# A change to a kernel

A Trainium2 kernel in raw Bass. Each change is traced through the code before it is run; then its result is given, and at the end why.

## The inputs

From the reference program:

~~~python
D_MODEL = 1024
BATCH = 1
SEQ = 256
DEPTH = 1
HEAD_DIM = 64
D_MIX = D_MODEL
MOBA_HEADS = (D_MIX // 2) // HEAD_DIM
NSA_HEADS = (D_MIX // 2) // HEAD_DIM
NSA_KV_GROUPS = 2
MOBA_BLOCK = 256
MOBA_TOPK = 3
MOBA_QCHUNK = 32
NSA_CMP_LEN = 32
NSA_CMP_STRIDE = 16
NSA_CMP_HIDDEN = 256
NSA_SLC_BLOCK = 64
NSA_SLC_TOPN = 16
NSA_WINDOW = 512
NSA_QCHUNK = 64
NSA_N_GATES = 3
REL_BUCKETS = 32
REL_MAX_EXACT = REL_BUCKETS // 2
REL_MAX_DIST = 128
N_BIAS_HEADS = MOBA_HEADS + NSA_HEADS
D_FF = 2816
RMS_EPS = 1e-6
PROJ_SIZES = (MOBA_HEADS * HEAD_DIM,) * 3 + (NSA_HEADS * HEAD_DIM,) + (NSA_KV_GROUPS * HEAD_DIM,) * 6 + (NSA_HEADS * NSA_N_GATES,)
D_IN_PROJ = sum(PROJ_SIZES)
PROJ_SPLITS = tuple(int(s) for s in np.cumsum(PROJ_SIZES)[:-1])
DEPTH_2 = 2
CHUNK = 64
N_MEM = 256
MIX_WIDTH = (D_MODEL * 3) // 4
N_MIX_HEADS = MIX_WIDTH // HEAD_DIM
MEM_WIDTH = D_MODEL - MIX_WIDTH
N_MEM_HEADS = MEM_WIDTH // HEAD_DIM
DECAY_LORA = 64
AAA_LORA = 64
GATE_LORA = 128
def setup_inputs(seed=0):
    out = dict(first_inputs(seed))
    for name, value in second_inputs(seed + 1).items():
        if name != "x":
            out[name + "_2"] = value
    return out
def setup_inputs(seed=0):
    import zlib
    import numpy as np
    out = dict(_drawn_inputs(seed))
    spreads = {}
    factors = {'norm_mix': 2.929,
     'cmp_pos_k': 4.331,
     'norm_ffn2': 2.804,
     'rwkv_w_up_2': 8.0,
     'rwkv_k_k_2': 4.895,
     'rwkv_k_a_2': 2.915,
     'rwkv_lnx_g_2': 8.0,
     'rwkv_lnx_b_2': 8.0}
    for name, (base, spread) in spreads.items():
        noise = np.random.default_rng([zlib.crc32(name.encode()), seed]).standard_normal(out[name].shape)
        drawn = base * np.exp(spread * noise) if base else spread * noise
        out[name] = __import__('jax').numpy.asarray(drawn.astype(out[name].dtype))
    for name, factor in factors.items():
        out[name] = (out[name] * factor).astype(out[name].dtype)
    return out
~~~

## The kernel

This version passes the check below. Parts that the changes do not touch are left out, as marked.

~~~python
import math
from contextlib import ExitStack
import numpy as np
import concourse.bass as bass
from concourse import mybir
F32 = mybir.dt.float32
F32R = mybir.dt.float32r
ALU = mybir.AluOpType
ACT = mybir.ActivationFunctionType
AX = mybir.AxisListType
NT = 256
DM = 1024
# ... lines 13 to 36 left out
U_FFN1, U_MIX, U_FFN2, U_MEM, U_FFN3, U_RWKV, U_FFN4, U_FFN5, U_SB, U_FFN6 = (
    int(v) for v in np.cumsum([0, 33, 20, 33, 2, 33, 15, 33, 33, 14]))
U_BORROWED = U_RWKV + 11
def raw_slot(u):
    return (2 * U_RWKV + 29 - u if u in (U_RWKV + 14, U_RWKV + 15) else u) % NRAW
def raw_before(u):
    return {U_RWKV + 14: U_RWKV + 12, U_RWKV + 15: U_BORROWED, U_RWKV + 17: U_RWKV + 15, U_RWKV + 18: U_RWKV + 14}.get(u, u - NRAW)
# ... lines 44 to 58 left out
class Signal:
    def __init__(self, sem):
        self.sem, self.n, self.count = sem, 0, {}
    def inc(self, *event, by=1):
        self.n += by
        assert self.count.setdefault(event, self.n) == self.n, event
        return self.sem, by
    def after(self, *event):
        return self, event
# ... lines 68 to 70 left out
    def wait_ge(self, signal, event):
        if not self.real:
            return
        value = signal.count[event]
        if self.passed.get(id(signal), 0) < value:
            self.passed[id(signal)] = value
            self.e.wait_ge(signal.sem, value)
class Space:
    pass
def ar(k, at, n, shape=None, **sizes):
    v = k.AR[:, at:at + n]
    return v if shape is None else v.rearrange(shape, **sizes)
def tiles_and_signals(nc, ctx, k):
# ... lines 84 to 101 left out
    k.AR = sb("AR", [128, 20992])
    k.P = [ctx.enter_context(nc.psum_tensor(f"P{i}", [128, 512], F32)) for i in range(8)]
# ... lines 104 to 122 left out
    k.s_ea, k.s_ev = sig("ea"), sig("ev")
    k.s_pe, k.s_po = sig("pe"), sig("po")
# ... lines 125 to 131 left out
def load_units(k, sp, first, last):
    for u in range(first, last):
        old = raw_before(u)
        if old >= 0:
            if KINDS[old]:
                sp.wait_ge(*k.s_lo.after(old))
            else:
                sp.wait_ge(*k.s_used.after(old))
        if old == U_BORROWED:
            sp.wait_ge(*k.s_ev.after("heads", 1, 1))
        s = k.s_raw[raw_slot(u)]
        sp.e.dma_start(k.raw[raw_slot(u)][:, :], k.ws[u, :, :]).then_inc(*s.inc(u, by=16))
def hi_to(k, act, last):
    while act.hi <= min(last, NU - 1):
        u = act.hi
        act.hi += 1
        if KINDS[u]:
            n = SPLIT_NO[u]
            act.wait_ge(*k.s_raw[raw_slot(u)].after(u))
            if n >= NHI:
                act.wait_ge(*k.s_used.after(SPLIT[n - NHI]))
            act.e.activation(k.whi[n % NHI][:, :], k.raw[raw_slot(u)][:, :], ACT.Copy).then_inc(*k.s_hi.inc(u))
# ... lines 154 to 168 left out
def mm(pe, o, l, r, start=True, stop=True):
    return pe.e.matmul(o, l, r, start=start, stop=stop, skip_group_check=True)
# ... lines 171 to 188 left out
def turn_scalar(k, act, t, used, quarters=QUARTERS, banks=(4, 5, 6, 7)):
    if used is not None:
        act.wait_ge(*k.s_used.after(used))
    for n, (a, g) in enumerate(quarters):
        pv, oh, _ = turned(k, banks[n], a, g)
        act.wait_ge(*k.s_tr.after(t, a, g))
        act.e.activation(oh, pv, ACT.Copy).then_inc(*k.s_xh.inc(t, a, g))
# ... lines 196 to 292 left out
def norm_scalar(k, act, norm, first, between, middle, then):
    norm.scalar(act, 0)
    hi_to(k, act, first)
    turn_scalar(k, act, norm.t, None, FIRST, (4, 5))
    hi_to(k, act, between)
    norm.scalar(act, 1)
    hi_to(k, act, middle)
    turn_scalar(k, act, norm.t, None, SECOND, (6, 7))
    hi_to(k, act, then)
# ... lines 302 to 314 left out
def second_tensor(k, pe, t, u, n):
    wh, wl = weights(k, u)
    pe.wait_ge(*k.s_lo.after(u))
    for g, s in LEAD_PARTS:
        own, _ = lead_parts(k, n, s)
        pe.wait_ge(*k.s_xl.after(t, 1, g))
        for c in range(4 * g, 4 * g + 4):
            w = slice((s * 8 + c) * 128, (s * 8 + c) * 128 + 128)
            mm(pe, k.P[LEAD_BANKS[n][s]][:, 256:512], wh[:, w], k.xt[:, c, 1, :, :], False, c == 7)
            last = mm(pe, own, wl[:, w], k.xt[:, c, :, 0, :], False, c == 7)
# ... lines 325 to 339 left out
def lead_scalar(k, act, t, u, n, cross, scale=1.0):
    act.wait_ge(*k.s_used.after(u))
    for s in range(2):
        _, low = lead_parts(k, n, s)
        act.e.activation(cross[:, s, :].rearrange("p (a t) -> p a t", a=2), low, ACT.Copy,
                         scale=scale).then_inc(*k.s_tb.inc(t, n, s))
def lead_vector(k, dve, t, n, cross, out, scale=1.0):
    for s in range(2):
        own, _ = lead_parts(k, n, s)
        dve.wait_ge(*k.s_tb.after(t, n, s))
        dve.e.scalar_tensor_tensor(out=out[:, s, :].rearrange("p (a t) -> p a t", a=2), in0=own, scalar=scale,
# ... lines 351 to 371 left out
def load_gains(k, q, name, rows):
    for j, r in enumerate(rows):
        src = bass.AP(k.gains.tensor, r * DM, [[0, 128], [1, DM]])
        q.e.dma_start(gains_tile(k, name)[:, j, :], src).then_inc(*k.s_gn[j].inc(name, by=16))
# ... lines 376 to 409 left out
def wide_tensor(k, pe, u, b, s, rows_=(0, 8)):
    wh, wl = weights(k, u)
    own, _ = wide_parts(k, b)
# ... lines 413 to 416 left out
    for c in range(*rows_):
        last = mm(pe, own, wl[:, tile(c)], k.xt[:, c, :, 0, :], False, c == 7)
    return last
def wide_scalar(k, act, event, b, cross, scale=1.0):
    act.e.activation(cross.rearrange("p (a t) -> p a t", a=2), wide_parts(k, b)[1], ACT.Copy,
# ... lines 422 to 434 left out
        last = mm3(pe, k.P[2 * a + h][:, :], hh[:, a, :], hl[:, a, :], wh[:, c:c + 512], wl[:, c:c + 512], j + i == 0,
                   2 * j + i == NF - 1)
# ... lines 437 to 439 left out
        last = product(i, 0)
# ... lines 441 to 444 left out
        last = product(i, 1)
# ... lines 446 to 487 left out
        last = down_tensor(k, pe, u, j, i, 1)
# ... lines 489 to 491 left out
def first_pair_scalar(k, act, t, U):
    for n in range(2):
        lead_scalar(k, act, t, U + n, n, k.cross[n])
    hi_to(k, act, U + 4)
# ... lines 496 to 498 left out
    for f in range(2):
        act.wait_ge(*k.s_hf.after(t, f))
        hh, _ = hidden(k, f)
        act.e.activation(hh, k.HF[:, f, :].rearrange("p (a t) -> p a t", a=2), ACT.Copy).then_inc(*k.s_hh.inc(t, f))
# ... lines 503 to 515 left out
def ffn_scalar(k, act, t, U, filler=None):
    if t == "f1":
        first_pair_scalar(k, act, t, U)
    for n, (kind, f) in enumerate(ORDER[t]):
# ... lines 520 to 522 left out
        if n < len(ORDER[t]) - 1:
            hi_to(k, act, u + 3)
        if kind == "g":
# ... lines 526 to 542 left out
            act.e.activation(hh, k.HF[:, f % 2, :].rearrange("p (a t) -> p a t", a=2), ACT.Copy).then_inc(*k.s_hh.inc(t, f))
# ... lines 544 to 617 left out
    (u, n), last = units
# ... lines 619 to 624 left out
class Attention:
# ... lines 626 to 671 left out
    def vector(self, dve, i):
        k, name, nl = self.k, self.name, len(self.L)
        mx = k.MX
        if i < self.n:
# ... lines 676 to 679 left out
            for a in range(2):
# ... lines 681 to 685 left out
                else:
                    dve.e.tensor_reduce(mx[:, q + a:q + a + 1], k.P[b][:, o:o + w], AX.X,
# ... lines 688 to 697 left out
    def scalar(self, act, i):
# ... lines 699 to 711 left out
        if 1 <= i <= self.n and (i - 1) % 3 == 0:
# ... lines 713 to 717 left out
            act.e.activation(self.Pt[r][:, 0:w], k.P[self.rp[j % len(self.rp)]][:, 0:w],
                             ACT.Copy).then_inc(*k.s_cc.inc(name, j))
PAIRS = ((1, 0), (1, 1), (2, 0), (2, 1), (1, 2), (1, 3), (2, 2), (2, 3), (0, 0), (0, 1), (0, 2), (0, 3))
PAIR_COLS = ((0, 128), (128, 256))
def mixer_tiles(k):
# ... lines 723 to 728 left out
    k.BASE = k.AR[0:33, 13312:13824]
    k.RELX = k.AR[0:33, 13824:13840]
    k.VALS = k.AR[0:16, 13840:14352]
# ... lines 732 to 822 left out
        last = tr(k, pe, k.P[4][:, j:j + 128], k.PL[2 * (i % 2) + x][:, j:j + 128])
# ... lines 824 to 829 left out
def pair_copy_scalar(k, act, i):
# ... lines 831 to 833 left out
    act.e.activation(k.PT[0], k.P[4][:, 0:384], ACT.Copy).then_inc(*k.s_c0.inc("mixer", i))
# ... lines 835 to 851 left out
def pairs_high_scalar(k, act, lot):
    b, j = PAIR_LOTS[lot]
    act.e.activation(k.xt[:, j:j + 2, :, 0, :], pairs_to_tiles(k, b), ACT.Copy).then_inc(*k.s_xh.inc("mixer", lot))
# ... lines 855 to 867 left out
def bias_scalar(k, act, j):
    if j == 8:
        act.wait_ge(*k.s_hank.after(1))
        for a in range(2):
            c = 159 - 128 * a
            act.e.activation(k.CB[:, :, a, :], k.HANK[:, :, c:c + 225:16], ACT.Copy).then_inc(*k.s_ea.inc("cb", a))
def bias_pool(k, pool):
    pool.wait_ge(*k.s_ev.after("dist"))
    for i in range(16):
        pool.wait_ge(*k.s_used.after(U_FFN1 + 3 + i))
        pool.e.dma_start(k.dist[:, 8 * i:8 * i + 8, :], k.VALS.unsqueeze(1).to_broadcast([16, 8, 512])).then_inc(
            *k.s_dist.inc(i, by=16))
    n, m = 511, 128 * 512
    pool.wait_ge(*k.s_dist.after(15))
    for i in range(4):
        pool.wait_ge(*k.s_used.after(U_FFN1 + 19 + i))
        pool.e.dma_start(k.BIAS[:, 4 * i:4 * i + 4, :],
                         bass.AP(k.dist.tensor, 4 * i * m + 127, [[n, 128], [m, 4], [1, 256]])).then_inc(*k.s_bias.inc(i, by=16))
    for i in range(2):
        pool.wait_ge(*k.s_used.after(U_FFN1 + 23 + i))
        pool.e.dma_start(k.HANK[:, 4 * i:4 * i + 4, :],
                         bass.AP(k.dist.tensor, (8 + 4 * i) * m + 127, [[n, 128], [m, 4], [1, 384]])).then_inc(*k.s_hank.inc(i, by=16))
# ... lines 890 to 899 left out
        last = mm(pe, k.P[5][j:j + 32, 256 * s:256 * s + 256], k.BKF[:, o:o + 32], w[:, l * 256:(l + 1) * 256], lp < 4, lp >= 12)
# ... lines 901 to 917 left out
def cmp_tensor(k, pe, step):
    P = k.P
    if step == 0:
# ... lines 921 to 928 left out
        last.then_inc(*k.s_pe.inc("kc"))
# ... lines 930 to 952 left out
def cmp_vector(k, dve, step):
    P = k.P
    if step == 0:
        dve.wait_ge(*k.s_pe.after("kc"))
        dve.e.tensor_copy(k.KC2, P[5][:, 0:30]).then_inc(*k.s_ev.inc("kc"))
# ... lines 958 to 965 left out
    if step == 2:
        dve.wait_ge(*k.s_ev.after("cl", 0))
        dve.e.tensor_reduce(k.CMX, k.CLv, AX.X, ALU.max).then_inc(*k.s_dv.inc("cmx", 0))
# ... lines 969 to 973 left out
    if step == 3:
        dve.wait_ge(*k.s_ea.after("cp"))
        dve.e.tensor_reduce(k.CDEN, k.CPv, AX.X, ALU.add).then_inc(*k.s_dv.inc("cden", 0))
# ... lines 977 to 986 left out
def cmp_scalar(k, act, step):
# ... lines 988 to 990 left out
    if step in CT_STEPS:
        q = CT_STEPS.index(step)
        act.wait_ge(*k.s_pe.after("ct", q))
        act.e.activation(k.CT[0:15, q * 512:(q + 1) * 512], k.P[5][0:15, :], ACT.Copy).then_inc(*k.s_ea.inc("ct", q))
# ... lines 995 to 1001 left out
        last = mm3(pe, k.P[a][:, :], k.xt[:, c, a, 0, :], k.xt[:, c, a, 1, :], wh[:, w], wl[:, w], c == 0, c == 7)
# ... lines 1003 to 1038 left out
        last = out_tensor(k, pe, U + 16, 2, True, 1, (half,))
# ... lines 1040 to 1094 left out
def mixer_scalar(k, act):
    U, P = U_MIX, k.P
    def head_cols_out(u, b, t, scale, n):
        act.wait_ge(*k.s_used.after(u))
        act.e.activation(t, to_tiles(k, b), ACT.Copy, scale=scale).then_inc(*k.s_ea.inc("qk", n))
    for n in range(3):
        lead_scalar(k, act, "mx", U + n, n, k.mx_cross[n], 0.125 if n == 2 else 1.0)
        hi_to(k, act, U + 3 + n)
# ... lines 1103 to 1106 left out
    hi_to(k, act, U + 7)
    for i in range(13):
# ... lines 1109 to 1137 left out
        if i == 8:
            for a in range(2):
                act.wait_ge(*k.s_used.after(U + 15))
                act.e.activation(k.VA[:, a, :], P[a][:, :], ACT.Copy).then_inc(*k.s_ea.inc("va", a))
# ... lines 1142 to 1144 left out
        hi_to(k, act, U + {1: 11, 2: 13, 3: 14, 4: 15, 6: 16, 7: 17, 8: 18, 10: 19}.get(i, 0))
    act.wait_ge(*k.s_ap.after("mixer", 11))
    pairs_high_scalar(k, act, "moba 1")
    hi_to(k, act, U + 21)
# ... lines 1149 to 1161 left out
    U, P = U_MIX, k.P
# ... lines 1163 to 1204 left out
def mixer_pool(k, pool):
    pool.wait_ge(*k.s_ea.after("cb", 1))
    pool.e.dma_start(k.W2, k.w2[:, :]).then_inc(*k.s_w2.inc(by=16))
    pool.wait_ge(*k.s_tt.after("mx", 0, 1))
    for s in range(2):
        pool.e.dma_start(k.X2[64:128, s, 0, 0:255], k.KV[0:64, s, 1:256]).then_inc(*k.s_dup[4 + 2 * s].inc(by=16))
        pool.e.dma_start(k.X2[0:64, s, 1, :], k.KV[64:128, s, :]).then_inc(*k.s_dup[5 + 2 * s].inc(by=16))
# ... lines 1212 to 1214 left out
    for i, (dst, s) in enumerate(((k.KS2, 0), (k.KW2, 1))):
        pool.wait_ge(*k.s_tt.after("mx", 1, s))
        pool.e.dma_start(dst[64:128, 0, :], k.KSW[0:64, s, :]).then_inc(*k.s_dup[2 * i].inc(by=16))
        pool.e.dma_start(dst[0:64, 1, :], k.KSW[64:128, s, :]).then_inc(*k.s_dup[2 * i + 1].inc(by=16))
# ... lines 1219 to 1248 left out
def mem_scalar(k, act, norm):
    turn_scalar(k, act, "mem", None, QUARTERS[0:3], (4, 5, 6))
    norm.scalar(act, 0)
    hi_to(k, act, U_FFN3)
    turn_scalar(k, act, "mem", U_FFN2 + 32, QUARTERS[3:4], (7,))
    norm.scalar(act, 1)
    hi_to(k, act, U_FFN3 + 1)
    for a in range(2):
        act.wait_ge(*k.s_used.after(U_MEM))
        act.e.activation(k.MV[:, a, :], k.P[a][:, 0:256], ACT.Copy).then_inc(*k.s_ea.inc("mv", a))
# ... lines 1259 to 1261 left out
    act.e.activation(k.MK, k.P[2][:, :].rearrange("p (j m) -> p j m", j=2), ACT.Copy).then_inc(*k.s_ea.inc("mk"))
    hi_to(k, act, U_FFN3 + 2)
    turn_scalar(k, act, norm.t, None, SECOND, (6, 7))
    hi_to(k, act, U_FFN3 + 3)
def mem_vector(k, dve, norm):
# ... lines 1267 to 1275 left out
    lo_to(k, dve, U_FFN3)
    turn_vector(k, dve, norm.t, FIRST, (4, 5))
    lo_to(k, dve, U_FFN3 + 1)
# ... lines 1279 to 1302 left out
def rwkv_tiles(k):
    k.S = S = [ar(k, 1536 * i, 1536) for i in range(13)]
# ... lines 1305 to 1312 left out
    k.KR = k.AR[:, 8 * 1536:10 * 1536].rearrange("p (j s c t) -> p j c s t", j=6, c=4, s=2)
# ... lines 1314 to 1318 left out
    k.Vt, k.Bt, k.Kt, k.KKt = rows(S[2]), rows(S[0]), rows(S[3]), rows(S[5])
    k.AT, k.CTm, k.RBT, k.RKT, k.X, k.XT, k.T1, k.AM = (blocks(S[i]) for i in (5, 6, 7, 12, 10, 11, 4, 1))
    k.CV, k.U0, k.G = (blocks(S[i]) for i in (6, 4, 11))
# ... lines 1322 to 1330 left out
def eight(b, k):
    return k.P[b][:, :].rearrange("p (i t) -> p i t", i=8)
# ... lines 1333 to 1339 left out
def shifted_scalar(k, act, n):
# ... lines 1341 to 1345 left out
    else:
        act.wait_ge(*k.s_used.after(U_RWKV + n))
    act.wait_ge(*k.s_po.after("om"))
    for s in range(2):
        z = first + s
        act.e.activation(dst[:, z - base, :], projected(k, n, s), ACT.Copy,
# ... lines 1352 to 1364 left out
def rwkv_inputs_tensor(k, pe):
    U, P = U_RWKV, k.P
# ... lines 1367 to 1385 left out
        last = summed(j)
# ... lines 1387 to 1393 left out
        last = mm(pe, P[1 + n][:, i * NT:(i + 1) * NT], k.SPREAD[r, 128 * j:128 * j + 128], k.NRM[0][r, :])
# ... lines 1395 to 1434 left out
def rwkv_inputs_scalar(k, act):
    U = U_RWKV
# ... lines 1437 to 1440 left out
    for n in range(3):
        lead_scalar(k, act, "rw", U + n, n, k.rw_cross[n])
        hi_to(k, act, U + n + 3)
# ... lines 1444 to 1446 left out
    hi_to(k, act, U + 6)
    shifted_scalar(k, act, 3)
    hi_to(k, act, U + 7)
# ... lines 1450 to 1454 left out
    for n in range(3):
        shifted_scalar(k, act, 4 + n)
        low_rank_scalar(k, act, n)
        if n < 2:
            hi_to(k, act, U + 8 + n)
    act.wait_ge(*k.s_ea.after("dg"))
    act.wait_ge(*k.s_pe.after("low", 2))
    act.e.activation(k.DGK, k.LT[:, 1, :], ACT.Copy).then_inc(*k.s_ea.inc("dgk"))
    for j in range(3):
        decayed_scalar(k, act, j)
    for n in range(3):
        shifted_scalar(k, act, 7 + n)
        hi_to(k, act, U + 10 + n)
        decayed_scalar(k, act, 3 + n)
    act.wait_ge(*k.s_used.after(U + 10))
    act.e.activation(k.MQ, to_tiles(k, QUERY_BANK), ACT.Copy, scale=0.125).then_inc(*k.s_ea.inc("mq"))
# ... lines 1471 to 1489 left out
def rwkv_inputs_vector(k, dve):
    U = U_RWKV
# ... lines 1492 to 1524 left out
def rwkv_inputs_pool(k, pool):
# ... lines 1526 to 1528 left out
    pool.e.dma_start(k.GUP, k.gup[:, :]).then_inc(*k.s_gup.inc(by=16))
    pool.e.dma_start(k.LORA, k.lora[:, :]).then_inc(*k.s_lora.inc(by=16))
# ... lines 1531 to 1533 left out
    pool.e.dma_start(k.S[11][:, 0:960], k.cst[:, C_SEL:C_TRI]).then_inc(*k.s_sel.inc(by=16))
    scale_pool(k, pool, "f4", 1.0, "rw", k.s_used.after(U_RWKV + 2))
# ... lines 1536 to 1539 left out
        pool.e.tensor_tensor(k.LD[:, j, :], k.Cc[:, j, :], k.LD[:, j, :], ALU.subtract).then_inc(*k.s_po.inc("before", j))
# ... lines 1541 to 1553 left out
def by_tokens_tensor(k, pe, name, src, need, banks, after, through=None):
# ... lines 1555 to 1564 left out
def by_tokens_scalar(k, act, name, dst, banks):
    for n in (0, 2):
        act.wait_ge(*k.s_pe.after("turn", name, n))
        act.e.activation(dst[:, n // 2, 0:512], k.P[banks[n]][:, :], ACT.Copy).then_inc(*k.s_ea.inc("turn", name, n))
# ... lines 1569 to 1574 left out
GROUPS = [slice(8 * g, 8 * g + 8) for g in range(3)]
# ... lines 1576 to 1580 left out
        last = mm(pe, k.P[BONUS_BANKS[n]][:, i * NT:(i + 1) * NT], k.cs[:, C_BLK:C_BLK + 128], k.SQ[:, 2 * n + i, :])
# ... lines 1582 to 1593 left out
        last = mm(pe, k.P[GATE_BANKS[n]][:, i * NT:(i + 1) * NT], k.GUP[:, (2 * n + i) * 128:(2 * n + i) * 128 + 128], k.DGK)
    last.then_inc(*k.s_pe.inc("gates", n))
def rwkv_products_tensor(k, pe):
    P = k.P
# ... lines 1598 to 1632 left out
def rwkv_products_scalar(k, act):
    by_tokens_scalar(k, act, "v", k.Vt, V_BANKS)
    for n, after in ((0, 1), (2, 2), (1, 2)):
        act.wait_ge(*k.s_pe.after("gates", after))
        act.e.activation(k.GT2[:, 2 * n:2 * n + 2, :], to_tiles(k, GATE_BANKS[n]), ACT.Copy).then_inc(*k.s_ea.inc("gates", n))
# ... lines 1638 to 1662 left out
    q, key, P = k.recall[h]["q"], k.recall[h]["k"], k.P[RECALL_BANKS[0]]
# ... lines 1664 to 1666 left out
        last = mm(pe, P[:, a * 256:(a + 1) * 256], q[:, a * 128:(a + 1) * 128], key)
# ... lines 1668 to 1673 left out
        last = tr(k, pe, k.P[RECALL_BANKS[1]][:, j:j + 128], k.rpr[:, j:j + 128])
# ... lines 1675 to 1682 left out
def recall_maxima_vector(k, dve, h):
    m = k.MX[:, 4 * h:4 * h + 4]
    dve.wait_ge(*k.s_as.after("recall", h))
    dve.e.tensor_reduce(m[:, 0:2], k.P[RECALL_BANKS[0]][:, :].rearrange("p (a n) -> p a n", a=2), AX.X,
# ... lines 1687 to 1694 left out
        last = act.e.activation(k.rpr[:, a * 256:(a + 1) * 256], k.P[RECALL_BANKS[0]][:, a * 256:(a + 1) * 256], ACT.Exp,
                                bias=k.MX[:, 4 * h + 2 + a:4 * h + 3 + a], scale=1.0, accum_out=k.DEN[:, 2 * h + a:2 * h + a + 1])
    last.then_inc(*k.s_ax.inc("recall", h))
def recall_copy_scalar(k, act, h):
    act.wait_ge(*k.s_at.after("recall", h))
    act.e.activation(k.rpr, k.P[RECALL_BANKS[1]][:, :], ACT.Copy).then_inc(*k.s_cc.inc("recall", h))
# ... lines 1701 to 1717 left out
def memo_scalar(k, act):
    act.wait_ge(*k.s_tr.after("memo"))
    act.e.activation(k.xt[:, 6:8, :, 0, :], memo_turned(k), ACT.Copy).then_inc(*k.s_xh.inc("memo"))
# ... lines 1721 to 1733 left out
def inverse_x(k, l, s, e):
    return k.s_ev.after("x", l, s, e) if l else k.s_ev.after("x", 0, s)
def cross_products(k, pe, s, l, r, turned_in):
    for j in range(6):
        for p, e in ((0, 0), (1, 0), (0, 1), (1, 1)):
            own, turned_ = 12 * s + 2 * j + e, 12 * s + 6 * e + j
            n, src, dst = (turned_, p ^ e, p) if turned_in else (own, p, p ^ e)
# ... lines 1741 to 1743 left out
def values_tensor(k, pe, g):
    P = k.P[VALUE_BANKS[g]]
    pe.wait_ge(*(k.s_ea.after("turn", "b", 0), k.s_ev.after("turn", "b", 1), k.s_ea.after("cv", 0))[g])
    for i in range(8):
        q, h = divmod(8 * g + i, 12)
        for o in (0, 64):
            last = mm(pe, P[o:o + 64, i * 64:(i + 1) * 64], k.CTm[o:o + 64, 8 * g + i, :], head_cols(k.Vt[o:o + 64, q, :], h))
    last.then_inc(*k.s_pe.inc("cv", g))
def values_scalar(k, act, g):
    act.wait_ge(*k.s_pe.after("cv", g))
    act.e.activation(k.CV[:, GROUPS[g], :], eight(VALUE_BANKS[g], k), ACT.Copy, scale=-1.0).then_inc(*k.s_ea.inc("cv", g))
# ... lines 1755 to 1758 left out
        last = tr(k, pe, k.P[KEY_BANKS[g]][:, i * 128:(i + 1) * 128], k.KR[:, j, 2 * a:2 * a + 2, 0, :].rearrange("p c t -> p (c t)"))
    last.then_inc(*k.s_pe.inc("kk", g))
def reading_keys_scalar(k, act, g):
    act.wait_ge(*k.s_pe.after("kk", g))
    act.e.activation(k.S[5][:, 512 * g:512 * g + 512], k.P[KEY_BANKS[g]][:, :], ACT.Copy).then_inc(*k.s_ea.inc("kk", g))
def rwkv_inverse_tensor(k, pe):
    def level(l, s):
        for e in range(2):
            pe.wait_ge(*inverse_x(k, l - 1, s, e))
        pe.wait_ge(*k.s_po.after("am", l, s))
        cross_products(k, pe, s, k.AM, k.X, False).then_inc(*k.s_pe.inc("t", l, s))
# ... lines 1770 to 1832 left out
def rwkv_inverse_vector(k, dve):
    i64 = k.cs[:, C_I64:C_I64 + 64].unsqueeze(1).to_broadcast([128, 6, 64])
    def first_inverse(s):
# ... lines 1836 to 1838 left out
        dve.e.transpose(k.X[:, c, :], k.XT[:, c, :]).then_inc(*k.s_ev.inc("x", 0, s))
    def turned_inverse(l, s):
        for e in range(2):
            dve.wait_ge(*inverse_x(k, l, s, e))
        dve.wait_ge(*(k.s_ea.after("xt", l - 1, s) if l else (k.s_ea.after("turn", "k", 2), k.s_ev.after("turn", "k", 3))[s]))
        dve.e.transpose(six(k, TURN_BANKS[s]), alternate(k.X, s, 1)).then_inc(*k.s_ev.inc("xt", l, s, 1))
        dve.e.transpose(part(k.XT, s, 0), alternate(k.X, s, 0)).then_inc(*k.s_ev.inc("xt", l, s, 0))
    def updated(l, s):
        for e in range(2):
            dve.wait_ge(*k.s_pe.after("x", l, s))
            dve.wait_ge(*inverse_x(k, l - 1, s, e))
            o, i = alternate(k.X, s, e), six(k, INV_BANKS[s][e])
            if l < 5:
                dve.e.tensor_tensor(o, o, i, ALU.subtract).then_inc(*k.s_ev.inc("x", l, s, e))
            else:
                dve.e.tensor_copy(o, i).then_inc(*k.s_ev.inc("x", l, s, e))
    def last_first(s):
        for p in range(2):
            dve.wait_ge(*k.s_pe.after("t", 5, s))
            dve.e.tensor_tensor(part(k.T1, s, p), i64, six(k, INV_BANKS[s][p]), ALU.subtract).then_inc(*k.s_ev.inc("t", 5, s, p))
    first_inverse(0)
    turned_inverse(0, 0)
    first_inverse(1)
    turned_inverse(0, 1)
    updated(1, 0)
    for l in range(2, 6):
        h = l - 2
        if l > 2:
            turned_inverse(l - 2, 1)
        turned_inverse(l - 1, 0)
        if l == 5:
            last_first(0)
        if h:
            recall_normed_vector(k, dve, h - 1)
        recall_maxima_vector(k, dve, h)
        updated(l - 1, 1)
        updated(l, 0)
    turned_inverse(4, 1)
    last_first(1)
    recall_normed_vector(k, dve, 3)
    updated(5, 1)
    memo_vector(k, dve)
def rwkv_inverse_scalar(k, act):
    def first(l, s):
        if l < 5:
            for p in range(2):
                act.wait_ge(*k.s_pe.after("t", l, s))
                act.e.activation(part(k.T1, s, p), six(k, INV_BANKS[s][p]), ACT.Copy).then_inc(*k.s_ea.inc("t", l, s, p))
    def crossing(l, s):
        for p in range(2):
            act.wait_ge(*k.s_ev.after("xt", l, s, 1))
            last = act.e.activation(crossed(k.XT, s, 1, p), six(k, TURN_BANKS[s])[64 * p:64 * p + 64, :, :], ACT.Copy)
        last.then_inc(*k.s_ea.inc("xt", l, s))
    values_scalar(k, act, 0)
    values_scalar(k, act, 1)
    crossing(0, 0)
    first(1, 0)
    values_scalar(k, act, 2)
    crossing(0, 1)
    first(1, 1)
    for l in range(2, 6):
        h = l - 2
        if h:
            recall_copy_scalar(k, act, h - 1)
        if l > 2:
            crossing(l - 2, 1)
        first(l, 0)
        crossing(l - 1, 0)
        recall_exp_scalar(k, act, h)
        first(l, 1)
    recall_copy_scalar(k, act, 3)
    crossing(4, 1)
    for g in range(3):
        reading_keys_scalar(k, act, g)
    memo_scalar(k, act)
def parity(k, bb, o):
    return lambda h: k.P[bb[h % 2]][o:o + 64, (h // 2) * 64:(h // 2) * 64 + 64]
def of_parity(t, i):
    return t.rearrange("p (j b d) -> p j b d", j=6, b=2)[:, :, i, :]
def six(k, b):
# ... lines 1919 to 1925 stand in the diff
    o = 64 * (c % 2)
    return t[o:o + 64, c // 2, :]
# ... lines 1928 to 1933 stand in the diff
            for n, c in enumerate(chunks):
                h = 2 * j + (i + n) % 2
                o = 64 * (h % 2)
                last = mm(pe, k.P[banks[c]][o:o + 64, j * 64:(j + 1) * 64], l(c, h), r(c, h), start and j == 0, stop)
    return last
def rwkv_chunks_tensor(k, pe):
    P = k.P
    def values_to_states(chunks):
        state_product(k, pe, Z_BANKS, chunks, lambda c, h: head_cols(of_chunk(k.Kt, c), h),
                      lambda c, h: head_cols(of_chunk(k.Vt, c), h), True, False)
# ... lines 1944 to 1953 stand in the diff
        pe.wait_ge(*k.s_ev.after("state", c - 1))
        for h in range(12):
            o, j = 64 * (h % 2), h // 2
            last = mm(pe, P[Z_BANKS[c]][o:o + 64, j * 64:(j + 1) * 64], k.KR[o:o + 64, j, c, 0, :], k.STT[c][o:o + 64, j, :],
                      False, True)
        last.then_inc(*k.s_pe.inc("z", c))
    def read_own(q):
        for t, r, first in ((k.RKT, lambda c, h: head_cols(of_chunk(k.Vt, c), h), True), (k.RBT, lambda c, h: block(k.U0, c, h), False)):
            for i in range(2):
                for h in range(i, 12, 2):
                    for c in (2 * q, 2 * q + 1):
                        last = mm(pe, parity(k, READ_BANKS[q], 64 * (c % 2))(h), block(t, c, h), r(c, h), first and h < 2, not first)
        last.then_inc(*k.s_pe.inc("own", q))
    def read_state(c):
        pe.wait_ge(*k.s_pe.after("own", c // 2))
        pe.wait_ge(*k.s_ev.after("h", c))
        pe.wait_ge(*k.s_ev.after("state", c - 1))
        for h in range(12):
            o, j = 64 * (h % 2), h // 2
            last = mm(pe, parity(k, READ_BANKS[c // 2], 64 * (c % 2))(h), k.KR[o:o + 64, j, c, 1, :], k.STT[c][o:o + 64, j, :],
                      False, True)
# ... lines 1975 to 1997 stand in the diff
                  True, True).then_inc(*k.s_pe.inc("h", 1))
    state_product(k, pe, H_BANKS, (3,), lambda c, h: block(k.G, c, h), lambda c, h: block(k.RBT, c, h),
                  True, True).then_inc(*k.s_pe.inc("h", 3))
    next_state(1)
    for c in (1, 2):
        pe.wait_ge(*k.s_ev.after("h", c))
    read_own(0)
    next_state(2)
    read_state(1).then_inc(*k.s_pe.inc("read", 0))
    read_own(1)
    read_state(2)
    read_state(3).then_inc(*k.s_pe.inc("read", 1))
def out_memo_tensor(k, pe):
    pe.wait_ge(*k.s_xl.after("memo"))
    pe.wait_ge(*k.s_ev.after("state", 2))
# ... lines 2013 to 2022 stand in the diff
            act.e.activation(k.SQR[:, a, 384 * i:384 * i + 384], k.P[READ_BANKS[a][i]][:, 0:384],
                             ACT.Square).then_inc(*k.s_ea.inc("squares", a, i))
    def root(a):
        var = k.VAR[:, 12 * a:12 * a + 12]
        act.wait_ge(*k.s_ev.after("var", a))
        act.e.activation(var, var, ACT.Sqrt).then_inc(*k.s_ea.inc("root", a))
    def high(a):
        for g, (lo, w) in enumerate(TOKEN_PARTS):
            act.wait_ge(*k.s_ev.after("heads", a, g))
# ... lines 2032 to 2037 stand in the diff
    high(1)
def rwkv_chunks_vector(k, dve):
    i64 = k.cs[:, C_I64:C_I64 + 64].unsqueeze(1).to_broadcast([128, 6, 64])
    def state(c):
        wl = k.WLv[:, :, c].unsqueeze(2).to_broadcast([128, 6, 64])
# ... lines 2043 to 2051 stand in the diff
        dve.e.tensor_tensor(k.KR[:, :, c, 0, :], i64, six(k, M_BANKS[c]), ALU.subtract).then_inc(*k.s_ev.inc("m", c))
    for c in (1, 2, 3):
        dve.wait_ge(*k.s_pe.after("h", max(1, c // 3 * 3)))
        dve.e.tensor_tensor(k.KR[:, :, c, 1, :], k.KR[:, :, c, 1, :], six(k, H_BANKS[c]),
                            ALU.subtract).then_inc(*k.s_ev.inc("h", c))
    state(1)
    state(2)
    for a in range(2):
        group_norm_vector(k, dve, a)
        lo_to(k, dve, U_RWKV + 13 + a)
        heads_vector(k, dve, a)
def group_norm_vector(k, dve, a):
    var, sq = k.VAR[:, 12 * a:12 * a + 12], k.SQR[:, a, :].rearrange("p (h d) -> p h d", h=12)
    for i in range(2):
        dve.wait_ge(*k.s_ea.after("squares", a, i))
    dve.e.tensor_reduce(var, sq, AX.X, ALU.add).then_inc(*k.s_dv.inc("squares", a))
    dve.wait_ge(*k.s_dv.after("squares", a))
    dve.e.tensor_scalar(var, var, 1.0 / 64, 64e-5, ALU.mult, ALU.add).then_inc(*k.s_ev.inc("var", a))
    dve.wait_ge(*k.s_ea.after("root", a))
    dve.e.reciprocal(var, var).then_inc(*k.s_dv.inc("normed", a))
    dve.wait_ge(*k.s_dv.after("normed", a))
    for i in range(2):
        cf = var[:, 6 * i:6 * i + 6].unsqueeze(2).to_broadcast([128, 6, 64])
        dve.e.tensor_tensor(of_parity(k.OUT[:, a, :], i), six(k, READ_BANKS[a][i]), cf, ALU.mult).then_inc(*k.s_ev.inc("normed", a, i))
def heads_tensor(k, pe, a):
    for i in range(2):
        pe.wait_ge(*k.s_ev.after("normed", a, i))
    for g, (lo, w) in enumerate(TOKEN_PARTS):
        for j in range(w):
            last = tr(k, pe, k.P[READ_BANKS[a][g]][:, j * 128:(j + 1) * 128], k.OUT[:, a, (lo + j) * 128:(lo + j) * 128 + 128])
        last.then_inc(*k.s_tr.inc("rwo", a, g))
def heads_vector(k, dve, a):
    for j in range(6):
        dve.wait_ge(*k.s_po.after("gates", j))
    for g, (lo, w) in enumerate(TOKEN_PARTS):
        pv = k.P[READ_BANKS[a][g]][:, 0:128 * w].rearrange("p (j t) -> p j t", j=w)
        y, at = k.Y[:, a, lo:lo + w, :], slice(128 * a, 128 * a + 128)
        dve.wait_ge(*k.s_tr.after("rwo", a, g))
        dve.e.tensor_tensor(y, pv, k.GT2[:, lo:lo + w, at], ALU.mult).then_inc(*k.s_dv.inc("gated", a, g))
        dve.wait_ge(*k.s_dv.after("gated", a, g))
        dve.e.tensor_tensor(y, y, k.BB[:, lo:lo + w, at], ALU.add).then_inc(*k.s_ev.inc("heads", a, g))
    for g, (lo, w) in enumerate(TOKEN_PARTS):
        dve.wait_ge(*k.s_xh.after("rwo", a, g))
        dve.e.tensor_tensor(k.xt[:, lo:lo + w, a, 1, :], k.Y[:, a, lo:lo + w, :], k.xt[:, lo:lo + w, a, 0, :].bitcast(F32),
                            ALU.subtract).then_inc(*k.s_xl.inc("rwo", a, g))
def rwkv_out_tensor(k, pe, lead):
    units = [(U_RWKV + 12 + n, n) for n in range(3)]
    heads_tensor(k, pe, 0)
    out_memo_tensor(k, pe)
    for g in range(2):
        pe.wait_ge(*k.s_xl.after("rwo", 0, g))
    for u, n in units:
        if n == 2:
            heads_tensor(k, pe, 1)
            out_half_tensor(k, pe, "rw", u, n)
        else:
            out_tensor(k, pe, u, n, False, 0)
    for g in range(2):
        pe.wait_ge(*k.s_xl.after("rwo", 1, g))
    for u, n in units[:2]:
        out_tensor(k, pe, u, n, False, 1).then_inc(*k.s_used.inc(u))
    out_rest_tensor(k, pe, "rw", *units[2], lead)
STICK_BANKS, SUM_BANKS, SB_MEMO_BANK = ((4, 5), (6, 7)), (2, 3, 4), 1
def z_bank(h):
    return STICK_BANKS[h // 2 % 2][h % 2]
def pair(p):
    return 2 * p, 2 * p + 1
def stick_tiles(k):
    S = k.S
    k.Q, k.K2, k.VS = pairs(S[0]), pairs(S[1]), rows(S[2])
    k.MN, k.MB = S[3][:, 0:384], S[3][:, 384:768]
    w3 = k.AR[:, 4 * 1536:10 * 1536].rearrange("p (i n) -> p i n", n=384)
    k.NA, k.LK, k.EE = ([w3[:, 8 * i + j, :] for j in range(8)] for i in range(3))
    k.LH, k.LL = ([t[:, :, :].rearrange("p s n -> p (s n)")[:, 384 * i:384 * i + 384] for i in range(2)] for t in (k.hhi, k.hlo))
    k.TRIRAW = S[3][:, 768:1024]
    k.TRI, k.ONES = k.tri[:, 0:128], k.tri[:, 128:256]
    W = [k.AR[:, 11 * 1536 + 512 * i:11 * 1536 + 512 * i + 512] for i in range(6)]
    k.recall2 = Attention(k, "recall2", mem_heads(k, k.MQ), W[0:3], W[0:3], W[3:6], [6], [7], (2, 3))
def masks_pool(k, pool):
    keep = k.cs[:, C_KEEP:C_KEEP + 128]
# ... lines 2132 to 2137 left out
    pool.e.dma_start(k.TRIRAW, k.cst[:, C_TRI:C_ALL]).then_inc(*k.s_tri.inc(by=16))
# ... lines 2139 to 2194 left out
        P = k.P[z_bank(h)]
# ... lines 2196 to 2213 left out
    P, o = k.P[SUM_BANKS[p // 2]], 256 * (p % 2)
# ... lines 2215 to 2229 left out
def stick_high_scalar(k, act, g):
    act.wait_ge(*k.s_used.after(U_SB + 9))
    act.wait_ge(*k.s_zp.after(2 * g + 1))
    act.e.activation(k.xt[:, 2 * g:2 * g + 2, :, 0, :], sums_to_tiles(k, g), ACT.Copy).then_inc(*k.s_xh.inc("sbh", g))
# ... lines 2234 to 2246 left out
def sb_memo_scalar(k, act):
    act.wait_ge(*k.s_used.after(U_SB + 9))
    act.wait_ge(*k.s_tr.after("sbmemo"))
    act.e.activation(k.xt[:, 6:8, :, 0, :], sb_memo_turned(k), ACT.Copy).then_inc(*k.s_xh.inc("sbmemo"))
# ... lines 2251 to 2259 left out
        last = mm3(pe, k.P[b][:, s * NT:(s + 1) * NT], wh[:, w], wl[:, w], k.xt[:, c, :, 0, :],
                   k.xt[:, c, :, 1, :], c == 0, c == 7)
# ... lines 2262 to 2328 left out
        last = out_tensor(k, pe, u, n, u == U + 10, part, of)
# ... lines 2330 to 2349 left out
def stick_mixer_scalar(k, act):
    U, P, att = U_SB, k.P, k.recall2
    act.e.preload_act_table_set("natural_log_exp_and_others")
    def head_cols_out(u, b, t, scale, name, n):
        act.wait_ge(*k.s_used.after(u))
        act.e.activation(t[:, 2 * n:2 * n + 2, :], to_tiles(k, b), ACT.Copy, scale=scale).then_inc(*k.s_ea.inc(name, n))
    for n in range(3):
        lead_scalar(k, act, "sb", U + n, n, k.cross[n], 0.125 if n < 2 else 1.0)
        if n != 1:
            hi_to(k, act, U + 4 + n)
    att.scalar(act, 0)
    z_scalar(k, act, 0)
    for i in range(1, 4):
        att.scalar(act, i)
        if i == 2:
            hi_to(k, act, U + 7)
    for a in range(2):
        act.wait_ge(*k.s_used.after(U + 4))
        act.e.activation(k.VS[:, a, 0:512], P[a][:, :], ACT.Copy).then_inc(*k.s_ea.inc("vs", 0, a))
# ... lines 2369 to 2371 left out
    hi_to(k, act, U + 8)
    head_cols_out(U + 5, 0, k.Q, 0.125, "qs", 1)
    z_scalar(k, act, 1)
    hi_to(k, act, U + 9)
# ... lines 2376 to 2378 left out
    hi_to(k, act, U + 10)
# ... lines 2380 to 2383 left out
    hi_to(k, act, U + 11)
    act.wait_ge(*k.s_used.after(U + 9))
    act.e.activation(k.VS[:, :, 512:768], to_tiles(k, 0), ACT.Copy).then_inc(*k.s_ea.inc("vs", 1))
# ... lines 2387 to 2391 left out
    hi_to(k, act, U + 12)
    z_scalar(k, act, 5)
    stick_scalar(k, act, 4)
    hi_to(k, act, U + 13)
    stick_scalar(k, act, 5)
    hi_to(k, act, U + 14)
    stick_high_scalar(k, act, 2)
    hi_to(k, act, U + 15)
    load_root(k, act)
def stick_mixer_vector(k, dve):
    U, att = U_SB, k.recall2
    lo_to(k, dve, U + 2)
    for n, out in enumerate((k.MQ, k.Q[:, 0:2, :], k.K2[:, 0:2, :])):
        lead_vector(k, dve, "sb", n, k.cross[n], out, 0.125 if n < 2 else 1.0)
        lo_to(k, dve, U + 3 + n)
    for i in range(3):
        att.vector(dve, i)
    log_vector(k, dve, 0)
    split_vector(k, dve, 0)
    att.vector(dve, 3)
    lo_to(k, dve, U + 6)
    for i in (4, 5):
        att.vector(dve, i)
    mem_normalise(k, dve, att, k.memo)
    stick_vector(k, dve, 0)
    lo_to(k, dve, U + 7)
    log_vector(k, dve, 1)
    split_vector(k, dve, 1)
    lo_to(k, dve, U + 8)
    stick_vector(k, dve, 1)
    log_vector(k, dve, 2)
    split_vector(k, dve, 2)
    lo_to(k, dve, U + 9)
    log_vector(k, dve, 3)
    stick_vector(k, dve, 2)
    split_vector(k, dve, 3)
    lo_to(k, dve, U + 10)
    sb_memo_vector(k, dve)
    stick_low_vector(k, dve, 0)
    stick_vector(k, dve, 3)
    lo_to(k, dve, U + 11)
    log_vector(k, dve, 4)
    split_vector(k, dve, 4)
    stick_low_vector(k, dve, 1)
    lo_to(k, dve, U + 12)
    stick_vector(k, dve, 4)
    log_vector(k, dve, 5)
    split_vector(k, dve, 5)
    lo_to(k, dve, U + 13)
    stick_vector(k, dve, 5)
    stick_low_vector(k, dve, 2)
    lo_to(k, dve, U + 14)
def sync_program(k, sp):
    def tokens(a):
        sp.e.dma_start(k.x[:, a, :], k.x_in[a * 128:(a + 1) * 128, :]).then_inc(*k.s_x[a].inc(by=16))
    def columns(g):
        w = slice(512 * g + (8 if g else 0), 512 * g + 520)
        sp.e.dma_start(k.XCOL[:, w], k.x_col[:, w]).then_inc(*k.s_col[g].inc(by=16))
    def first_part(g):
        w = slice(256 * g, 256 * g + 256)
        sp.e.dma_start(begin_half(k.raw[0])[:, :, w], begin_half(k.ws[0, :, :])[:, :, w]).then_inc(*k.s_part[0][g].inc(by=16))
    def part(s):
        w = slice(1024 * s, 1024 * s + 1024)
        sp.e.dma_start(k.raw[1][:, w], k.ws[1, :, w]).then_inc(*k.s_part[1][s].inc(by=16))
    for g in range(4):
        columns(g)
        first_part(g)
    for s in range(2):
        part(s)
    load_units(k, sp, 2, NRAW)
    for a in range(2):
        tokens(a)
    def gains(name, rows_, after):
        for w in after:
            sp.wait_ge(*w)
        load_gains(k, sp, name, rows_)
    def normed(t):
        return [k.s_xn.after(t, a, h) for a in range(2) for h in range(2)]
    load_units(k, sp, NRAW, 6)
    sp.e.dma_start(k.vc[:, :], k.vec[:, :]).then_inc(*k.s_vec.inc(by=16))
    sp.e.dma_start(k.cs[:, C_KEEP:C_END], k.cst[:, C_KEEP:C_END]).then_inc(*k.s_cst.inc(by=16))
    gains("mx", (0,), [])
    load_units(k, sp, 6, U_MIX + 6)
    load_units(k, sp, U_MIX + 6, U_MIX + 10)
    gains("f2", (1,), normed("mx"))
    load_units(k, sp, U_MIX + 10, U_FFN2 + 6)
# ... lines 2478 to 2484 stand in the diff
    load_units(k, sp, U_RWKV + 17, U_FFN4 + 6)
    gains("f5", (7, 8), normed("f4"))
    load_units(k, sp, U_FFN4 + 6, U_FFN5 + 6)
    gains("sb", (9, 10), normed("f5"))
    load_units(k, sp, U_FFN5 + 6, U_FFN6 + 1)
    gains("f6", (11, 12), [k.s_tr.after("sbmemo")])
    load_units(k, sp, U_FFN6 + 1, U_FFN6 + 6)
    gains("end", (13, 14), normed("f6"))
    load_units(k, sp, U_FFN6 + 6, NU)
    for a in range(2):
        for h in range(2):
            sp.wait_ge(*k.s_xn.after("end", a, h))
        sp.e.dma_start(k.out[a * 128:(a + 1) * 128, :], k.x[:, a, :]).then_inc(*k.s_out.inc(a, by=16))
    sp.wait_ge(*k.s_out.after(1))
def pool_program(k, pool):
    pool.e.memset(k.ONE, 1.0).then_inc(*k.s_po.inc("one"))
    pool.e.dma_start(k.cs[:, 0:C_KEEP], k.cst[:, 0:C_KEEP]).then_inc(*k.s_id.inc(by=16))
    pool.e.dma_start(k.BASE, k.base[:, :]).then_inc(*k.s_base.inc(by=16))
    pool.e.dma_start(k.RELX, k.relx[:, :]).then_inc(*k.s_rel.inc(by=16))
    bias_pool(k, pool)
    mixer_pool(k, pool)
    pool.wait_ge(*k.s_am.after("mixer", 11, 1))
    pool.e.dma_start(k.MEM, k.mem_in.rearrange("(a p) n -> p a n", p=128)).then_inc(*k.s_mem.inc(by=16))
    pool.wait_ge(*k.s_hf.after("f3", 5))
    for a in range(2):
        for h in range(2):
            pool.wait_ge(*k.s_xn.after("f3", a, h))
        pool.e.tensor_scalar(k.x[:, a, :], k.XN[:, a, :], 2 * ALPHA, None, ALU.mult).then_inc(*k.s_al.inc("rw", a))
    rwkv_inputs_pool(k, pool)
    rwkv_inverse_pool(k, pool)
    scale_pool(k, pool, "f5", 0.5, "f4", k.s_hf.after("f4", 5))
    scale_pool(k, pool, "sb", 0.5, "f5", k.s_hf.after("f5", 5))
    masks_pool(k, pool)
    scale_pool(k, pool, "f6", 1.0, "sb", k.s_used.after(U_SB + 2))
    scale_pool(k, pool, "end", 0.5, "f6", k.s_hf.after("f6", 5))
def norms(k):
    k.norm = {
        "mx": Rms(k, "mx", lambda a: k.sm[:, 12 + a:13 + a], ffn_sums(k, "f1", U_FFN1), "mx"),
        "f2": Rms(k, "f2", lambda a: 1.0, rows_done(k, "mx", U_MIX + 19), "f2", "mx"),
        "f3": Rms(k, "f3", lambda a: 0.5, ffn_sums(k, "f2", U_FFN2), "f3", "f2"),
        "rw": LayerNorm(k, "rw", 0.5, ffn_sums(k, "f3", U_FFN3), "rw"),
        "f4": LayerNorm(k, "f4", 1.0, rows_done(k, "rw", U_RWKV + 14), "f4"),
        "f5": LayerNorm(k, "f5", 0.5, ffn_sums(k, "f4", U_FFN4), "f5"),
        "sb": LayerNorm(k, "sb", 0.5, ffn_sums(k, "f5", U_FFN5), "sb"),
        "f6": LayerNorm(k, "f6", 1.0, rows_done(k, "sb", U_SB + 13), "f6"),
        "end": LayerNorm(k, "end", 0.5, ffn_sums(k, "f6", U_FFN6), "end"),
    }
def begin_half(t):
    return (t if len(t.shape) == 2 else t[:, :, :]).rearrange("p (s n) -> p s n", s=2)
def begin_slot(s, c):
    return slice((s * 8 + c) * 128, (s * 8 + c) * 128 + 128)
def begin_high(k, pe, u, s, c):
    wh, _ = weights(k, u)
    return mm(pe, k.P[LEAD_BANKS[u][s]][:, :], wh[:, begin_slot(s, c)],
              k.xt[:, c, :, :, :].rearrange("p a s t -> p (a s t)"), c == 0, False)
def begin_low(k, pe, u, s, c):
    _, wl = weights(k, u)
    own, _ = lead_parts(k, u, s)
    return mm(pe, own, wl[:, begin_slot(s, c)], k.xt[:, c, :, 0, :], False, c == 7)
def warm_tensor(k, pe):
    pe.wait_ge(*k.s_po.after("one"))
    for n in range(14):
        mm(pe, k.P[7][:, 0:128], k.ONE, k.ONE)
def begin_tensor(k, pe):
    def lows(g):
        pe.wait_ge(*(k.s_lo.after("part", 0, g) if g < 3 else k.s_lo.after(0)))
        for c in (2 * g, 2 * g + 1):
            for s in range(2):
                last = begin_low(k, pe, 0, s, c)
        return last
    warm_tensor(k, pe)
    for g in range(4):
        pe.wait_ge(*k.s_hi.after("part", 0, g))
        for c in (2 * g, 2 * g + 1):
            pe.wait_ge(*k.s_xl.after("f1", c))
            for s in range(2):
                begin_high(k, pe, 0, s, c)
        if g:
            lows(g - 1)
    lows(3).then_inc(*k.s_used.inc(0))
# ... lines 2565 to 2580 left out
        last = mm(pe, k.P[7][:, 128 * a:128 * a + 128], k.ONE, k.DIAG[:, a, :])
# ... lines 2582 to 2589 left out
def begin_scalar(k, act):
    act.wait_ge(*k.s_dv.after("one"))
    act.e.activation(k.sm[:, 31:32], k.sm[:, 30:31], ACT.Sqrt)
    def high(c):
        act.wait_ge(*k.s_col[c // 2].after())
        act.wait_ge(*k.s_col[0].after())
        act.e.activation(k.xt[:, c, :, 0, :], k.XRAW[:, c, :, :], ACT.Copy,
# ... lines 2597 to 2601 left out
    for g in range(4):
# ... lines 2603 to 2606 left out
        act.e.activation(begin_half(k.whi[0])[:, :, w], begin_half(k.raw[0])[:, :, w],
                         ACT.Copy).then_inc(*k.s_hi.inc("part", 0, g))
    for s in range(2):
        w = slice(1024 * s, 1024 * s + 1024)
        act.wait_ge(*k.s_part[1][s].after())
        act.e.activation(k.whi[1][:, w], k.raw[1][:, w], ACT.Copy).then_inc(*k.s_hi.inc("part", 1, s))
    act.hi = U_FFN1 + 2
    hi_to(k, act, U_FFN1 + 2)
# ... lines 2615 to 2618 left out
    hi_to(k, act, U_FFN1 + 3)
    act.e.activation(k.sm[:, 31:32], k.sm[:, 30:31], ACT.Silu)
    act.wait_ge(*k.s_pe.after("rrow"))
    act.e.activation(k.RROW, k.P[7][:, 0:256], ACT.Copy).then_inc(*k.s_ea.inc("rrow"))
# ... lines 2623 to 2657 left out
def tensor_program(k, pe):
# ... lines 2659 to 2668 left out
    lead_tensor(k, pe, "f3", tiles(k.XN), first_units(U_FFN3), [k.s_ea.after("mk")])
    ffn_tensor(k, pe, "f3", U_FFN3, lead("rw", k.x))
    lead_tensor(k, pe, "rw", tiles(k.x), first_units(U_RWKV))
# ... lines 2672 to 2684 left out
def scalar_program(k, act):
# ... lines 2686 to 2692 left out
    ffn_scalar(k, act, "f3", U_FFN3)
    norm_scalar(k, act, k.norm["rw"], U_RWKV + 2, U_RWKV + 2, U_RWKV + 2, U_RWKV + 3)
# ... lines 2695 to 2708 left out
def vector_program(k, dve):
# ... lines 2710 to 2716 left out
    ffn_vector(k, dve, "f3", U_FFN3)
# ... lines 2718 to 2885 left out
~~~

## The check

Each version is built for the chip and then run in the instruction-level simulator with its race detector on. The run must end, and the outputs must be finite and agree with the reference within bounds. A version can fail by a data race, a semaphore race, a deadlock, NaN or inf, wrong values, a read of memory that it has not written, or a refusal by the build. The simulator fills memory that was never written with NaN and refuses most reads of bytes that still belong to an earlier tile.

## Change 1, to the kernel above

~~~diff
--- before.py
+++ after.py
@@ -1919,7 +1919,7 @@
     return k.P[b][:, 0:384].rearrange("p (j d) -> p j d", j=6)
 def head_cols(t, h):
     return t[:, h * 64:(h + 1) * 64]
-U_BANKS, G_BANKS = (1, 2, 3), (6, 7, 0)
+BY_INVERSE_BANKS = (6, 0, 1, 2, 3, 7)
 Z_BANKS, M_BANKS, H_BANKS = (4, 5, 1), (None, 2, 3), (None, 6, 7, 0)
 READ_BANKS = ((6, 7), (4, 5))
 def of_chunk(t, c):
@@ -1928,6 +1928,8 @@
 def block(t, c, h):
     o = 64 * (c % 2)
     return t[o:o + 64, 12 * (c // 2) + h, :]
+def inverted(k, m, s):
+    return k.P[BY_INVERSE_BANKS[m]][:, :].rearrange("p (i s t) -> p i s t", i=4, s=2)[:, :, s, :]
 def state_product(k, pe, banks, chunks, l, r, start, stop):
     for j in range(6):
         for i in range(2):
@@ -1944,10 +1946,13 @@
     def updates_to_states(chunks):
         return state_product(k, pe, Z_BANKS, chunks, lambda c, h: head_cols(of_chunk(k.Bt, c), h),
                              lambda c, h: block(k.U0, c, h), False, True)
-    def by_inverse(b, g, r):
-        for i in range(8):
+    def by_inverse(m):
+        kc = k.AR[:, 5 * 1536:7 * 1536].rearrange("p (s n t) -> p n s t", s=2, n=24)
+        for i in range(4):
+            n = 4 * m + i
             for o in (0, 64):
-                last = mm(pe, P[b][o:o + 64, i * 64:(i + 1) * 64], k.X[o:o + 64, 8 * g + i, :], r(8 * g + i, o))
+                last = mm(pe, P[BY_INVERSE_BANKS[m]][o:o + 64, i * 128:(i + 1) * 128].rearrange("p (s t) -> p s t", s=2),
+                          k.X[o:o + 64, n, :], kc[o:o + 64, n, :, :])
         return last
     def next_state(c):
         pe.wait_ge(*k.s_ev.after("m", c))
@@ -1975,23 +1980,20 @@
         return last
     pe.wait_ge(*k.s_ea.after("kk", 2))
     values_to_states((0, 1))
-    for g in range(3):
-        for s in range(2):
-            for e in range(2):
-                if s <= (8 * g + 7) // 12:
-                    pe.wait_ge(*inverse_x(k, 5, s, e))
-        by_inverse(U_BANKS[g], g, lambda i, o: k.CV[o:o + 64, i, :]).then_inc(*k.s_pe.inc("u0", g))
-    for g in range(3):
-        if g == 1:
+    for m in range(6):
+        for e in range(2):
+            pe.wait_ge(*inverse_x(k, 5, m // 3, e))
+        if BY_INVERSE_BANKS[m] == 7:
             pe.wait_ge(*k.s_xl.after("memo"))
-        by_inverse(G_BANKS[g], g, lambda i, o: head_cols(k.KKt[o:o + 64, i // 12, :], i % 12)).then_inc(*k.s_pe.inc("g", g))
-    pe.wait_ge(*k.s_ea.after("u0", 1))
+        by_inverse(m).then_inc(*k.s_pe.inc("by inverse", m))
+    pe.wait_ge(*k.s_ea.after("u0", 2))
     updates_to_states((0, 1)).then_inc(*k.s_pe.inc("z", 0))
-    pe.wait_ge(*k.s_ea.after("u0", 2))
+    pe.wait_ge(*k.s_ea.after("u0", 5))
+    pe.wait_ge(*k.s_ev.after("g", 2))
     values_to_states((2,))
     updates_to_states((2,))
-    for g in range(3):
-        pe.wait_ge(*k.s_ev.after("g", g))
+    for m in range(6):
+        pe.wait_ge(*k.s_ev.after("g", m))
     state_product(k, pe, M_BANKS, (1, 2), lambda c, h: block(k.G, c, h), lambda c, h: head_cols(of_chunk(k.Bt, c), h),
                   True, True).then_inc(*k.s_pe.inc("m"))
     state_product(k, pe, H_BANKS, (1, 2), lambda c, h: block(k.G, c, h), lambda c, h: block(k.RBT, c, h),
@@ -2013,10 +2015,10 @@
     out_both_tensor(k, pe, U_RWKV + 11, 3, True)
 def rwkv_chunks_scalar(k, act):
     load_root(k, act)
-    for g in range(3):
-        act.wait_ge(*k.s_pe.after("u0", g))
-        act.e.activation(k.U0[:, GROUPS[g], :], eight(U_BANKS[g], k), ACT.Copy).then_inc(*k.s_ea.inc("u0", g))
-    hi_to(k, act, U_RWKV + 14)
+    for m in range(6):
+        act.wait_ge(*k.s_pe.after("by inverse", m))
+        act.e.activation(k.U0[:, 4 * m:4 * m + 4, :], inverted(k, m, 1), ACT.Copy).then_inc(*k.s_ea.inc("u0", m))
+    hi_to(k, act, U_RWKV + 13)
     def squares(a):
         act.wait_ge(*k.s_pe.after("read", a))
         for i in range(2):
@@ -2032,6 +2034,7 @@
             act.e.activation(k.xt[:, lo:lo + w, a, 0, :], k.Y[:, a, lo:lo + w, :], ACT.Copy).then_inc(*k.s_xh.inc("rwo", a, g))
     squares(0)
     root(0)
+    hi_to(k, act, U_RWKV + 14)
     squares(1)
     high(0)
     root(1)
@@ -2043,9 +2046,9 @@
         dve.wait_ge(*k.s_pe.after("z", c))
         dve.e.tensor_tensor(k.STT[c + 1], six(k, Z_BANKS[c]), wl, ALU.mult).then_inc(*k.s_ev.inc("state", c))
     lo_to(k, dve, U_RWKV + 12)
-    for g in range(3):
-        dve.wait_ge(*k.s_pe.after("g", g))
-        dve.e.tensor_copy(k.G[:, GROUPS[g], :], eight(G_BANKS[g], k)).then_inc(*k.s_ev.inc("g", g))
+    for m in range(6):
+        dve.wait_ge(*k.s_pe.after("by inverse", m))
+        dve.e.tensor_copy(k.G[:, 4 * m:4 * m + 4, :], inverted(k, m, 0)).then_inc(*k.s_ev.inc("g", m))
     state(0)
     for c in (1, 2):
         dve.wait_ge(*k.s_pe.after("m"))
@@ -2478,7 +2481,9 @@
     gains("f3", (2,), normed("f2"))
     load_units(k, sp, U_FFN2 + 6, U_FFN3 + 6)
     gains("rw", (3, 4), normed("f3"))
-    load_units(k, sp, U_FFN3 + 6, U_RWKV + 15)
+    load_units(k, sp, U_FFN3 + 6, U_RWKV + 14)
+    sp.wait_ge(*k.s_pe.after("own", 0))
+    load_units(k, sp, U_RWKV + 14, U_RWKV + 15)
     gains("f4", (5, 6), [k.s_pe.after("read", 1)])
     load_units(k, sp, U_RWKV + 16, U_RWKV + 17)
     load_units(k, sp, U_RWKV + 15, U_RWKV + 16)
~~~

### Trace

1. Hunks in order.
 - Constants: `U_BANKS`, `G_BANKS` become `BY_INVERSE_BANKS = (6, 0, 1, 2, 3, 7)`.
 - New `inverted(k, m, s)`: a bank seen as 4 blocks x 2 x 64, one half chosen.
 - `by_inverse(m)`: four blocks per call, 128 output columns, moving operand from `AR[5*1536:7*1536]`.
 - PE order: six calls, event `("by inverse", m)` on `s_pe`; later waits become `u0` 2, `u0` 5, `g` 2 and `g` 0..5.
 - ACT: six `U0` copies; `hi_to` reaches U+13 there and U+14 after `root(0)`.
 - DVE: six `G` copies.
 - SP: `load_units` is split at U_RWKV+14 with a wait on `own` 0.

2. Does the joined operand hold the same values? `"p (s n t) -> p n s t", s=2, n=24` over 3072 columns gives t = 64. For s = 0, block n begins at S[5] column 64n. The old `head_cols(k.KKt[..., i // 12, :], i % 12)` is 768*(i//12) + 64*(i%12) = 64i, given `rows(S[5])` as two rows of 768. For s = 1, block n is S[6] column 64n, which is `k.CV = blocks(S[6])`. For m = 0, n runs 0..3; m = 2 gives 8..11; m = 5 gives 20..23. Coverage is 24 blocks, each once.

3. Do the outputs go to the right halves? Call i writes columns 128i to 128i+127, KKt product first, CV product second. `inverted(k, m, 1)` goes to U0 and `inverted(k, m, 0)` to G, matching the old pairing. Four calls fill 512 fp32, exactly a 2 KiB bank. K and M are 64 at start partition 0 or 64, N is 128. The moving AP steps 1536 elements along the same partition, so partitions still come from dim 0 alone. Legal.

4. Start flags: every `mm` here starts and stops by default, and nothing accumulates in these banks. A start clears bits, not data, as the Trainium skill states for PSUM, so earlier columns survive.

5. Are S[5] and S[6] written before use? S[5] is written by `reading_keys_scalar`, event `("kk", g)`; PE waits `k.s_ea.after("kk", 2)` first. CV is written by `values_scalar` 0..2 earlier on ACT with increments on the same `s_ea`, so that count covers them.

6. X: blocks 0..11 belong to s = 0, 12..23 to s = 1. m = 0,1,2 wait `inverse_x(k, 5, 0, e)`; m = 3,4,5 wait s = 1 (`m // 3`). No group straddles, unlike the old g = 1. Covered.

7. Could early U0 or G writes hit live data? U0 is S[4] = T1, G is S[11] = XT. U0 for m = 0 writes blocks 0..3 after `by inverse` 0. That matmul follows the inverse matmuls on PE, and the matmul page says MATMULs complete in program order, so their reads of T1 and XT are over. DVE writes to the s = 1 half of T1 and ACT writes to the s = 1 half of XT touch blocks 12 onward, provided `part` and `crossed` follow the 12-block split that `cross_products` shows (`12 * s`).

8. Are the banks free at first write? Bank 1 was already written after x(5, 0) alone. Banks 6 and 0 formerly followed x(5, 1) too; now m = 0 and m = 1 follow x(5, 0) only. `INV_BANKS`, `RECALL_BANKS` and `KEY_BANKS` are in lines left out, as is the placement of the memo transposes on PE. Whether `updated(5, 1)` or `recall_normed_vector(k, dve, 3)` still reads 6 or 0 cannot be decided. The order 6, 0, 1 then 2, 3 looks like an s split, and bank 7 keeps `k.s_xl.after("memo")`, but that is only suggestive.

9. Reuse afterwards. Banks 4 and 5 are not among the six. `values_to_states((2,))` writes bank 1, which held m = 2: its readers are `u0` 2 and `g` 2, and PE waits `u0` 5 and `g` 2. M banks 2 and 3 held m = 3, 4; H banks 6, 7, 0 held m = 0, 5, 1. All follow `u0` 5 and the loop over `g` 0..5. Closed by `for m in range(6): pe.wait_ge(*k.s_ev.after("g", m))`.

10. U0 for chunks 0 and 1: `block` reads 12*(c//2)+h, blocks 0..11, that is m 0..2; the wait on `u0` 2 suffices. Chunk 2 needs blocks 12..23, m 3..5, and `u0` 5 covers it, as it does `read_own`.

11. Do ACT and DVE meet in one bank? Both wait `("by inverse", m)`, then ACT reads the second half and DVE the first half of the same bank, all partitions, with nothing ordering the two. The PSUM page says reads against reads of two engines on one bank and quadrant raise a collision on the chip, with disjoint columns no defence. Formerly U and G lay in different banks. As a byte-level race this is nothing: both are reads, of disjoint columns, into S[4] and S[11]. Whether the simulator's detector treats read against read as a bank conflict is not shown. This stays the chief risk.

12. Does PE write a bank while it is read? While ACT and DVE read bank 6, PE fills 0, then 1, 2, 3, 7: distinct banks. The updates to 4 and 5 are distinct too.

13. Deadlock: SP now waits `own` 0 before unit U+14. `read_own(0)` needs `h` 1, 2, G, U0 and states, none of which needs unit U+14. ACT before `squares(0)` asks only for U+13, which SP loads before the wait. DVE needs `lo_to` U+13 only after `group_norm_vector(0)`, and U+14 after group norm 1. `hi_to(U_RWKV + 14)` sits between `root(0)` and `squares(1)`; its load needs `own` 0, already past because `squares(0)` waited `read` 0, and `lo` of U+12, first on DVE. No cycle.

14. Events: DVE and ACT use names 0..5 consistently, and the removed `s_pe` names `u0` and `g` have no printed user left. `own` 0 precedes `read` 1 in `s_pe` counts, so the later gains wait on SP remains monotonic.

15. Weighing: data mapping, aliasing, bank reuse and progress all close on printed lines. The riskiest new access is the paired read of one bank by ACT and DVE: its bytes are read-only until `u0` 5 and `g` 5 are waited for, which closes a data race but not a strict read-against-read bank rule. Second is the earlier write of banks 6 and 0. The forecast is a pass with real doubt, the alternative being a bank conflict.

Verdict before the run: it passes the check (chance of passing: 64 in 100).

### Result

The version failed with a data race.

~~~text
PsumBankConflict: PSUM bank conflict (core 0): Activation READ(P6) and the earlier DVE READ(P6) both use PSUM bank 6, partitions 0-31, and nothing orders them: the earlier instruction is DVE instruction #906 and engine Activation is only synchronized with DVE instructions through #901.
Prior Instruction I-15835 : DVE TensorCopy wait:S[s_pe]>=69 out=[dt.float32@AR_set+16896:[[20992, 128], [1, 256]]] in=[dt.float32@P6_set:[[512, 128], [128, 4], [1, 64]]]  update:S[s_ev]++1
Current Instruction I-1403 : ACT Activation wait:S[s_pe]>=69 out=[dt.float32@AR_set+6144:[[20992, 128], [1, 256]]] in=[dt.float32@P6_set+64:[[512, 128], [128, 4], [1, 64]], 0, 1, 0] func=ActivationFunctionType.Copy  update:S[s_ea]++1
~~~

## Trying a fix

Step 11 found it. At m = 0 DVE #906 (`G`, AR+16896) and ACT (`U0`, AR+6144) read P6 at offsets 0 and 64 after the same `s_pe>=69`; ACT knew DVE only through #901. All six banks need one reader ordered behind the other.

~~~diff
--- before.py
+++ after.py
@@ -2018,4 +2018,5 @@
     for m in range(6):
         act.wait_ge(*k.s_pe.after("by inverse", m))
+        act.wait_ge(*k.s_ev.after("g", m))
         act.e.activation(k.U0[:, 4 * m:4 * m + 4, :], inverted(k, m, 1), ACT.Copy).then_inc(*k.s_ea.inc("u0", m))
     hi_to(k, act, U_RWKV + 13)
~~~

Each `U0` copy now follows the `G` copy of its bank, for all six. DVE needs `by inverse` m, whose PE calls do not wait for `U0`, and `lo_to` U+12, whose high half ACT makes earlier, in `rwkv_inputs_scalar`; so no cycle appears. No increment or count changes. The doubt left is step 8: the earlier first writes of banks 0 and 1 to 3, hidden users of which may show only now. Chance of passing: 87 in 100.

The patched version passed the check.

The run confirms that ordering `U0` behind `G` clears the conflict; the patched version was not run on a chip. The patch cures the fault; each `U0` copy now also waits for what DVE does before the `G` copy of its bank, `lo_to` U+12 included. The forecast's "banks 0 and 1 to 3" misquotes step 8, which asks about banks 6 and 0. That no cycle arises through `lo_to` rested on left-out lines; the passing run met none.

## Why change 1 failed

The Trainium skill's PSUM page decides this: ScalarE and VectorE may not access one bank and quadrant at once, reads against reads and disjoint columns included. Before the change U0 came from `U_BANKS` (1, 2, 3) and G from `G_BANKS` (6, 7, 0), so the two loops never read the same bank and needed no order between them.

A run on a chip can go wrong: that page measures such a pair raising `PSUM_COLLISION`, with wrong data mostly returned. Whether they overlap in a given execution is timing (not run).

The trace in hindsight. Step 11 found the exact pair and the rule and kept them as "the chief risk", but left them undecided: "As a byte-level race this is nothing" and "Whether the simulator's detector treats read against read as a bank conflict is not shown." The PSUM page it cited counts reads against reads, and the printed loops place no order between the two engines. Step 15 then said that read-only bytes close "a data race but not a strict read-against-read bank rule", and forecast a pass on that split; the check reports the bank conflict as a data race, so that split could not carry a pass.

Step 15's "data mapping, aliasing, bank reuse and progress all close on printed lines" is false: step 7 leaned on `part` and `crossed`, step 8 stayed open, and step 13 leaned on `lo_to` and `KINDS`, all for want of left-out lines. Its "read-only until `u0` 5 and `g` 5 are waited for" is also wrong for bank 1, which PE rewrites after `u0` 5 and `g` 2, safely, as step 9 found. Step 8's open question on banks 6 and 0 drew no complaint in the patched version, which keeps that order; that settles nothing about the chip.

To carry over. When a change lets two engines access one PSUM bank and quadrant, check that something orders those accesses: if they overlap in time they collide, even when both are reads of disjoint columns.
